# A change to a kernel

A Trainium2 kernel in raw Bass. Each change is traced through the code before it is run; then its result is given, and at the end why.

## The inputs

From the reference program:

~~~python
D_MODEL = 1024
BATCH = 1
SEQ = 512
DEPTH = 1
D_MIX = D_MODEL
HEAD_DIM = 64
ATTN_WIDTH = D_MIX // 2
CONV_WIDTH = D_MIX - ATTN_WIDTH
N_HEADS = ATTN_WIDTH // HEAD_DIM
N_KV_HEADS = 2
GQA_GROUP = N_HEADS // N_KV_HEADS
KV_WIDTH = N_KV_HEADS * HEAD_DIM
N_CONV_GROUPS = CONV_WIDTH // HEAD_DIM
WINDOW = 128
CONV_K = 3
IN_WIDTH = ATTN_WIDTH + 2 * KV_WIDTH + 3 * CONV_WIDTH
N_KEYS = 128
N_EXPERTS = N_KEYS * N_KEYS
PEER_HEADS = 8
PEER_TOPK = 16
D_KEY = 256
D_HALF = D_KEY // 2
PEER_CHUNK = 128
EPS = 1e-6
NEG = -1e30
DEPTH_2 = 2
N_MIXERS = 2
MLA_HEADS = 8
MLA_Q_LORA = 256
MLA_KV_LORA = 256
MLA_NOPE = 128
MLA_ROPE = 64
MLA_V = 128
ROPE_THETA = 10000.0
Q_BLOCK = 128
HGRN_HEADS = 8
HGRN_DK = D_MODEL // HGRN_HEADS
HGRN_DV = D_MODEL // HGRN_HEADS
HGRN_CHUNK = 64
D_FF = ((8 * D_MODEL // 3 + 255) // 256) * 256
D_PLE = 256
LN_EPS = 1e-5
RMS_EPS = 1e-6
DEEPNORM_ALPHA = (2 * DEPTH_2) ** 0.25
DEEPNORM_BETA = (8 * DEPTH_2) ** -0.25
_drawn_inputs = setup_inputs
def setup_inputs(seed=0):
    out = dict(first_inputs(seed))
    for name, value in second_inputs(seed + 1).items():
        if name != "x":
            out[name + "_2"] = value
    return out
def setup_inputs(seed=0):
    import zlib
    import numpy as np
    out = dict(_drawn_inputs(seed))
    spreads = {}
    factors = {'norm1_g': 3.454,
     'b_in': 3.007,
     'attn_sinks': 8.0,
     'attn_out_g': 5.021,
     'conv_out_g': 5.349,
     'b_out': 4.044,
     'norm2_g': 4.016,
     'final_g': 3.237,
     'mla_q_norm_2': 8.0,
     'mla_kv_norm_2': 8.0,
     'hgrn_lb_logits_2': 8.0,
     'hgrn_out_norm_2': 5.839}
    for name, (base, spread) in spreads.items():
        noise = np.random.default_rng([zlib.crc32(name.encode()), seed]).standard_normal(out[name].shape)
        drawn = base * np.exp(spread * noise) if base else spread * noise
        out[name] = __import__('jax').numpy.asarray(drawn.astype(out[name].dtype))
    for name, factor in factors.items():
        out[name] = (out[name] * factor).astype(out[name].dtype)
    return out
~~~

## The kernel

This version passes the check below. Parts that the changes do not touch are left out, as marked.

~~~python
import numpy as np
import concourse.bass as bass
from concourse import mybir
from contextlib import ExitStack
F32 = mybir.dt.float32
F32R = mybir.dt.float32r
U32 = mybir.dt.uint32
I32 = mybir.dt.int32
ALU = mybir.AluOpType
ACT = mybir.ActivationFunctionType
AX = mybir.AxisListType.X
PLANES = 74
P = 128
T = 512
D = 1024
KC = D // P
TB = T // P
RING = 4
SPLIT = 2
# ... lines 20 to 24 left out
EARLY = 18
# ... lines 26 to 45 left out
    for tb in ROUTES[1:]:
# ... lines 47 to 56 left out
ROW_PLANES = (48, 54, 58, 8, 12, 32, 36, 40)
# ... lines 58 to 60 left out
def place_rows():
# ... lines 62 to 65 left out
    while slot < down - 1:
# ... lines 67 to 73 left out
        add = dot + (1 if dot < down else 2)
# ... lines 75 to 86 left out
ROWS_AT = place_rows()
# ... lines 88 to 108 left out
FIRST = {}
# ... lines 110 to 114 left out
PRODUCTS += [("dqkv", 6), ("uv", 8), ("qk", 24), ("w_o", 8), ("ffn_in0", 2 * FF), ("ffn_down0", 8),
             ("ple_proj0", 8), ("ple_gate0", 8), ("hgrn", 32), ("hgrn_o", 8), ("ffn_in1", 2 * FF),
             ("ffn_down1", 8), ("ple_proj1", 8), ("ple_gate1", 8)]
PROD = {}
_p = 0
for _name, _n in PRODUCTS:
    PROD[_name] = _p
    _p += _n
# ... lines 123 to 128 stand in the diff
for _name, _n in NORMS:
    NSQ[_name] = _s0
    _s0 += _n
SPLITS = [("norm1", 8), ("mix", 8), ("norm2", 8), ("x_mla", 8), ("ckv", 2), ("cq", 2), ("o_mla", 8), ("mix0", 8),
          ("ff0", FF), ("p0", 2), ("ffn0", 8), ("x_hgrn", 8), ("o_hgrn", 8), ("mix1", 8), ("ff1", FF), ("p1", 2),
          ("ffn1", 8)]
# ... lines 135 to 156 left out
def build(nc, stream, ada_w, x_in, params, positions, expert_rows, ple_in, out, gate_map, gelu_map):
    with ExitStack() as ctx:
        def sb(name, shape, dt=F32):
            return ctx.enter_context(nc.sbuf_tensor(name, shape, dt))
        def sem(name):
            return ctx.enter_context(nc.semaphore(name))
        ps = ctx.enter_context(nc.psum_tensor("ps", [P, 8, T], F32))
# ... lines 164 to 166 left out
        X = sb("X", [P, KC, T])
# ... lines 168 to 175 left out
        A = sb("A", [P, PLANES, T])
# ... lines 177 to 179 left out
        ones = sb("ones", [P, P])
        pick_halves = sb("pick_halves", [P, 28 + P])
        pick_block = sb("pick_block", [P, P + 96])
# ... lines 183 to 190 left out
        early_root = sb("early_root", [P, len(NORMS) + 1])
# ... lines 192 to 214 left out
        sq_ready = sem("sq_ready")
        sq_used = sem("sq_used")
        root_ready = sem("root_ready")
# ... lines 218 to 220 left out
        scaled_ready = sem("scaled_ready")
        h_ready = sem("h_ready")
# ... lines 223 to 231 stand in the diff
        scores_ready = sem("scores_ready")
        shift_ready = sem("shift_ready")
# ... lines 234 to 303 left out
        def col(name, j=0, n=1):
            return par[:, COL[name] + j:COL[name] + j + n]
        def plane(i):
            return A[:, i, :]
# ... lines 308 to 310 left out
            def do(self, ins):
                ins.then_inc(self.sem, 1)
                self.n += 1
                return self.n
            def wait(self, n=None):
                self.eng.wait_ge(self.sem, self.n if n is None else n)
# ... lines 317 to 319 left out
        ADA_FIRST, ADA_RING, ADA_LAST, ADA_END, ADA_SUMS = 24, 44, 52, 32, (60, 62, 16, 18, 20, 22)
# ... lines 321 to 323 left out
        def ada_planes(g):
            first = ADA_FIRST + 8 * g if g < 4 else ADA_RING + 8 * (g % 2) if g < 8 else ADA_LAST if g < 11 else ADA_END
# ... lines 326 to 355 left out
        FIGURES = 52
        index = A[:, FIGURES, 0:P].bitcast(U32)
# ... lines 358 to 361 left out
        DOWN_BANKS, TURNED_BANKS = (2, 6, 0), (2, 3, 0, 1, 4, 5, 6, 7)
        SUM_PLANES = (62, 24, 26, 28)
        POS_AT, ROPE_AT, ROPE_STEPS, ROPE_EVERY, SIN_AT = 2, 8, 12, 4, 60
        def row_buffer(n):
            first = ROW_PLANES[ROWS_AT[n][1]]
# ... lines 367 to 373 stand in the diff
        SLOTS = 8
        def two(first, h):
            return plane(first + h % 2)
        def out_gate(h):
            return plane((HGT, HGT + 1, HVF + 1)[h % 3])
        def states(h, c):
            first = HSTATE + 2 * (h % 2) + c // 4
# ... lines 381 to 385 left out
        NORM = {}
        NORM.update(norm1=(68, 72), heads=(68, 16), norm2=(68, 72), final=(68, 72),
                    cq=(68, 72), ckv=(68, 73), mix0=(68, 72), ffn0=(68, 72), mix1=(68, 72),
                    ffn1=(68, 72))
        AFTER = {"mix0": "mla", "ffn0": "ffn0", "mix1": "hgrn", "ffn1": "ffn1"}
        eps_col = {1e-6: eps[:, 0:1], 1e-5: eps[:, 1:2]}
        def sm(unit, c, n=1):
# ... lines 393 to 398 stand in the diff
        BLOCKED = ("norm1", "norm2", "final", "ckv", "cq", "mix0", "ffn0", "mix1", "ffn1")
        def by_tb(ap):
            return ap.rearrange("p (b t) -> p b t", b=TB)
        def blocked_rstd(name):
            at = P if name == "cq" else 0
            return ps[:, 4:8, at:at + P]
        RELEASED = ("w_in", "w_out", "w_query", "dqkv", "ffn_in0", "ple_gate0", "ffn_in1", "ple_gate1")
# ... lines 406 to 412 stand in the diff
                return "ckv", KN + 4 * (t // 3) + j
            pair = (0, 0, 1, 2, 0, 3)[t]
# ... lines 415 to 439 left out
        def _(pe):
            mm = nc.tensor.matmul
# ... lines 442 to 450 left out
            def three(out_, left, right, start, stop):
                (lh, ll), (rh, rl) = left, right
                first = mm(out_, lh, rh, start=start, stop=False)
# ... lines 454 to 483 left out
            def linear(name, operand, kb=8, tiles=None, first=0, count=None, mean_of=None, begun=False,
                       fill=lambda: None, ready=None, whole=lambda k: X[:, k, :]):
                t0 = FIRST[tiles or name]
                p0 = p_first = PROD[name] + first
                pad = 8 * -(-kb // 8) if kb > 8 else kb
                n = dict(PRODUCTS)[name] if count is None else count
                body = max(SPLIT, 2 * pad // 8)
                per = body * 8 // pad
                def some(t0, p0, i, np_, released=False, first=True):
                    for q in range(np_):
                        p = p0 + q
                        if q == 0 and released:
                            if first:
                                unsplit(name, ready, whole)
                            continue
                        pe.wait_ge(bank_free, i * per + p + 1)
                        for b in range(kb):
                            s, w = divmod(q * pad + b, 8)
                            if w == 0:
                                tile_in(t0 + s, i * body)
                            wh, wl = (x[(t0 + s) % SPLIT][:, w, :] for x in (whi, wlo))
                            if p == p_first + released:
                                pe.wait_ge(lo_ready, SPL[operand] + b + 1)
                            begun, last = three(ps[:, p % 2, :], (wh, wl), (hi(operand, b), lo(operand, b)), b == 0,
                                                b == kb - 1)
                            if w == 0:
                                begun.then_inc(tiles_started, 1)
                        last.then_inc(product_ready, 1)
                loops = n // per
# ... lines 513 to 526 stand in the diff
                        some(t0, p0, 0, per, released=True, first=not begun)
                    with pe.Fori(int(name in RELEASED), loops) as i:
                        some(t0, p0, i, per)
                    if n > loops * per:
                        some(t0 + loops * body, p0 + loops * per, 0, n - loops * per)
                else:
                    some(t0, p0, 0, n)
            def release(last):
                pe.wait_ge(product_ready, last)
                pe.sem_inc(tiles_started, 1)
# ... lines 537 to 547 stand in the diff
                if g >= 2:
                    pe.wait_ge(root_ready, g - 1)
# ... lines 550 to 560 stand in the diff
                for i in range(i0, i1):
                    c, j = NSQ["heads"] + i, HEADS_ORDER[i]
                    pe.wait_ge(sq_ready, c + 1)
                    mm(ps[:, 7, :], pick_halves[:, 28 - 4 * j:28 + P - 4 * j], plane(NORM["heads"][0] + c % 4),
                       start=i == 0, stop=i == KC - 1).then_inc(sq_used, 1)
            def spread(j):
                pe.wait_ge(rstd_ready, NUMBER["heads"] + 1)
                if j >= 4:
                    pe.wait_ge(scaled_ready, SCALED["heads"] + j - 3)
                mm(ps[:, 4 + j % 4, :], spread_halves[:, j, :], plane(NORM["heads"][1]), start=True, stop=True)\
                    .then_inc(spread_ready, 1)
            def spread_rstd(name):
                pe.wait_ge(rstd_ready, NUMBER[name] + 1)
                for tb in range(TB):
                    row = slice(32 * tb, 32 * tb + 1)
                    mm(blocked_rstd(name)[:, tb, :], ones[row, :], A[row, NORM[name][1], 0:P], start=True, stop=True)\
                        .then_inc(rstd_spread, 1)
            def ada_columns(part):
# ... lines 579 to 588 left out
            def ada_direct(part):
                bank, tiles = ada_bank(part), ada_planes(2 * part + 1)
# ... lines 591 to 919 left out
            for m in range(16):
# ... lines 921 to 935 left out
                for g in range(2):
                    for kb in range(n + 1):
                        last = mm(ps[:, 6, g * P:(g + 1) * P], A[:, VM + 2 * pair + g, kb * P:(kb + 1) * P],
                                  A[:, MPT[m % 2] + g, kb * P:(kb + 1) * P], start=kb == 0, stop=kb == n)
                last.then_inc(o_ready, 1)
            out_part("w_o", "o_mla", 0, 6, 8, 0)
# ... lines 942 to 948 stand in the diff
                    p, t = PROD[f"ple_proj{i}"] + q, FIRST[f"ple_proj{i}"] + q // 4
                    if q % 4 == 0:
                        tile_in(t)
                    pe.wait_ge(bank_free, p + 1)
                    for b in range(2):
                        wh, wl = (x[t % SPLIT][:, q % 4 * 2 + b, :] for x in (whi, wlo))
                        if q == 0:
                            pe.wait_ge(lo_ready, SPL[f"p{i}"] + b + 1)
                        begun, last = three(ps[:, p % 2, :], (wh, wl), (hi(f"p{i}", b), lo(f"p{i}", b)), b == 0, b == 1)
                        if q % 4 == 0 and b == 0:
                            begun.then_inc(tiles_started, 1)
                    last.then_inc(product_ready, 1)
            def ffn_and_ple(i):
                spread_rstd(f"mix{i}")
# ... lines 963 to 970 stand in the diff
                linear(f"ple_gate{i}", f"ffn{i}", ready=lambda k: pe.wait_ge(h_ready, KC * LN[f"ffn{i}"] + k + 1))
            ffn_and_ple(0)
            def hgrn_part(h, part, k0, k1):
                t, p = FIRST["hgrn"] + 4 * h + part, PROD["hgrn"] + 4 * h + part
# ... lines 975 to 987 left out
            def hgrn_first(k0, k1):
                unsplit("hgrn", lambda k: pe.wait_ge(residual_ready, RES["ple0"] + k + 1), lambda k: X[:, k, :], k0, k1)
# ... lines 990 to 1007 left out
            def hgrn_deltas(h):
                if h:
                    pe.wait_ge(state_ready, (NCH - 1) * h)
                for c in range(NCH - 1):
# ... lines 1012 to 1014 left out
                    ins = mm(ps[:, 3 + 2 * odd, w], A[r, HKT, w], A[r, HV + h % 2, w], start=True, stop=True)
# ... lines 1016 to 1050 left out
            for i in range(HEADS + 2):
                a, b, c = i, i - 1, i - 2
                for s in range(SLOTS):
# ... lines 1054 to 1065 left out
                    if c >= 0:
                        if s == 0:
                            hgrn_out(c)
                        if s == 2:
# ... lines 1070 to 1072 left out
                            mm(ps[:, 2, :], ones[:], plane(HSQ), start=True, stop=True).then_inc(hsum_ready, 1)
                    if 0 <= b < HEADS:
# ... lines 1075 to 1079 left out
                        if s == 1:
                            pe.wait_ge(bank_free, 2 + PROD["hgrn"] + 4 * b + VALUE + 1)
# ... lines 1082 to 1084 left out
                            pe.wait_ge(vt_taken, b + 1)
                            hgrn_deltas(b)
                        if s >= 1:
# ... lines 1088 to 1094 stand in the diff
        def _(act):
            fn = nc.scalar.activation
            def take(name, j, out_, func=ACT.Copy, **kw):
                p = PROD[name] + j
                act.wait_ge(product_ready, p + 1)
                fn(out_, ps[:, p % 2, :], func, **kw).then_inc(bank_free, 1)
            def norm(name, src, ready, width, eps):
                squares(name, src, ready)
                root(name, width, eps)
            def squares(name, src, ready):
# ... lines 1105 to 1107 left out
                for j in range(k):
                    c = NSQ[name] + j
                    if c >= 4:
                        act.wait_ge(sq_used, c - 3)
                    ready(j)
                    fn(plane(NORM[name][0] + c % 4), src(j), ACT.Square).then_inc(sq_ready, 1)
            def root(name, width, eps):
                k = SUMMED[name]
                g = NUMBER[name]
                act.wait_ge(sq_used, NSQ[name] + k)
                if name in BLOCKED:
                    fn(A[:, NORM[name][1], 0:P], ps[:, 2 + g % 2, 0:P], ACT.Sqrt, scale=1.0 / width,
                       bias=eps_col[eps]).then_inc(root_ready, 1)
                else:
                    fn(plane(NORM[name][1]), ps[:, 7, :], ACT.Sqrt, scale=1.0 / width, bias=eps_col[eps])\
                        .then_inc(root_ready, 1)
            def high(name, src, ready, func=ACT.Copy, **kw):
                for j in range(dict(SPLITS)[name]):
                    ready(j)
                    fn(hi(name, j), src(j), func, **{k: x(j) for k, x in kw.items()}).then_inc(hi_ready, 1)
# ... lines 1128 to 1162 left out
            def win_exps(u):
# ... lines 1164 to 1170 left out
                for g in range(4):
                    last = fn(pv[:, g, lo:2 * P], ps[:, 2 + g // 2, (g % 2) * 256 + lo:(g % 2) * 256 + 256], ACT.Exp,
                              bias=sm(u, g), accum_out=sm(u, 12 + g))
# ... lines 1174 to 1368 left out
            for b in range(TB):
# ... lines 1370 to 1373 left out
                bank = DOWN_BANKS[b - 1] if b else 4
# ... lines 1375 to 1393 left out
            def take_values(name, at, first):
                for j in range(2 * TB):
                    act.wait_ge(product_ready, PROD[name] + at + j + 1)
                    fn(A[:, first + 4 * (j % 2):first + 4 * (j % 2) + 4, j // 2 * P:j // 2 * P + P],
                       ps[:, j, :].rearrange("p (h e) -> p h e", h=4), ACT.Copy).then_inc(bank_free, 1)
# ... lines 1399 to 1403 left out
            scale = 192 ** -0.5
            def mla_exps(m):
# ... lines 1406 to 1409 left out
                for g in range(2):
                    last = fn(A[:, MPROBS[m % 2] + g, 0:(n + 1) * P], ps[:, 2 + g, 0:(n + 1) * P], ACT.Exp,
                              bias=sm(m, g), scale=scale, accum_out=sm(m, 12 + g))
                last.then_inc(exp_ready, 1)
            def mla_turned(m):
                w = (mla_unit(m)[0] + 1) * P
                fn(A[:, MPT[m % 2]:MPT[m % 2] + 2, 0:w], ps[:, 4:6, 0:w], ACT.Copy).then_inc(pt_taken, 1)
            def mla_out(m):
                n, pair = mla_unit(m)
                fn(A[:, OM + 2 * pair:OM + 2 * pair + 2, n * P:(n + 1) * P],
                   ps[:, 6, 0:2 * P].rearrange("p (c t) -> p c t", c=2), ACT.Copy).then_inc(o_taken, 1)
            def high_pair(pair):
                act.wait_ge(o_taken, UNITS + 4 * pair + 4)
                for j in range(2 * pair, 2 * pair + 2):
                    fn(hi("o_mla", j), plane(OM + j), ACT.Copy).then_inc(hi_ready, 1)
# ... lines 1425 to 1429 left out
            def mla_first():
                for i in range(PAIR_PRODUCTS, PAIR_PRODUCTS + 2):
# ... lines 1432 to 1442 stand in the diff
                    scaled(j)
                    act.wait_ge(scaled_ready, SCALED[name] + j + 1)
# ... lines 1445 to 1453 stand in the diff
                        act.wait_ge(product_ready, i * 4 + p + 1)
                        fn(plane(SG + j), ps[:, p % 2, :], ACT.Silu).then_inc(bank_free, 1)
                        act.wait_ge(product_ready, i * 4 + p + 2)
                        fn(plane(UU + j), ps[:, (p + 1) % 2, :], ACT.Copy).then_inc(bank_free, 1)
                        act.wait_ge(ff_ready, i * 2 + FF * f + j + 1)
# ... lines 1459 to 1470 stand in the diff
                    if j < KC:
                        take(f"ple_gate{f}", j, plane(TMPG + j), ACT.Sigmoid)
                    if f == 0 and j:
                        act.wait_ge(residual_ready, RES["ple0"] + j)
                        fn(hi("x_hgrn", j - 1), X[:, j - 1, :], ACT.Copy).then_inc(hi_ready, 1)
            ffn_and_ple(0)
            for i in range(HEADS + 3):
                a, b, c, d = i, i - 1, i - 2, i - 3
                if 0 <= b < HEADS:
# ... lines 1480 to 1482 left out
                    act.wait_ge(bank_free, 2 + PROD["hgrn"] + 4 * b + OUT_GATE + 1)
# ... lines 1484 to 1487 left out
                    fn(plane(HKT), ps[:, 2, :], ACT.Copy).then_inc(kt_taken, 1)
                if 0 <= c < HEADS:
# ... lines 1490 to 1497 left out
                    fn(plane(HSQ), ps[:, 4, :], ACT.Square).then_inc(hsq_ready, 1)
                    act.sem_inc(intra_taken, 1)
                if 0 <= b < HEADS:
# ... lines 1501 to 1503 left out
                    fn(two(HV, b), ps[:, 2, :], ACT.Copy).then_inc(vt_taken, 1)
                if 0 <= d < HEADS:
                    act.wait_ge(gated_ready, d + 1)
                    fn(hi("o_hgrn", d), two(HO, d), ACT.Copy).then_inc(hi_ready, 1)
                if a < HEADS:
# ... lines 1509 to 1514 left out
                    fn(two(HK, a), ps[:, p % 2, :], ACT.Sigmoid, scale=-1.0).then_inc(bank_free, 1)
                if 0 <= c < HEADS:
# ... lines 1517 to 1519 left out
                    fn(plane(HRS), ps[:, 2, :], ACT.Sqrt, scale=1.0 / P, bias=eps_col[1e-6]).then_inc(hroot_ready, 1)
                if a < HEADS:
# ... lines 1522 to 1532 left out
                    for lv in range(LEVELS):
                        e = a * LEVELS + lv
                        act.wait_ge(gap_ready, e + 1)
                        x = plane(HE + e % (2 * LEVELS))
                        fn(x, x, ACT.Exp).then_inc(gap_exp, 1)
                        if lv == 2:
# ... lines 1539 to 1546 stand in the diff
            v = nc.vector
            own = Steps(dve, dve_step)
            def taken(name, j):
                dve.wait_ge(bank_free, 2 + PROD[name] + j + 1)
            def inverse(name):
                dve.wait_ge(root_ready, NUMBER[name] + 1)
                r = A[:, NORM[name][1], 0:P] if name in BLOCKED else plane(NORM[name][1])
                v.reciprocal(r, r).then_inc(rstd_ready, 1)
            def scaled(name, j, src, gain, dst):
# ... lines 1556 to 1561 stand in the diff
                else:
                    rstd = plane(NORM[name][1])
                    dve.wait_ge(rstd_ready, NUMBER[name] + 1)
                v.scalar_tensor_tensor(out=dst, in0=src, scalar=gain, in1=rstd, op0=ALU.mult, op1=ALU.mult)\
                    .then_inc(scaled_ready, 1)
            def low(name, j, src, shift=None):
                dve.wait_ge(hi_ready, SPL[name] + j + 1)
                h = hi(name, j).bitcast(F32)
                if shift is None:
                    ins = v.tensor_tensor(lo(name, j), src, h, ALU.subtract)
                else:
                    ins = v.scalar_tensor_tensor(out=lo(name, j), in0=src, scalar=shift, in1=h, op0=ALU.add,
                                                 op1=ALU.subtract)
                ins.then_inc(lo_ready, 1)
# ... lines 1576 to 1591 left out
            t0, t1, t2 = small[:, 32:40], small[:, 40:48], small[:, 48:56]
# ... lines 1593 to 1610 left out
            def ada_accumulate(g, k0=0, k1=4):
                part, half = divmod(g, 2)
                tiles = ada_planes(g)
                total = ada_partial(part)
# ... lines 1615 to 1618 left out
                for k in range(k0, k1):
# ... lines 1620 to 1623 left out
                    if c == 0:
                        ins = v.tensor_scalar(total, tiles[:, k, :], cs[:, c:c + 1], None, ALU.mult)
                    else:
                        ins = v.scalar_tensor_tensor(out=total, in0=tiles[:, k, :], scalar=cs[:, c:c + 1], in1=total,
# ... lines 1628 to 1997 left out
            scale = 192 ** -0.5
            def mla_shift(m):
# ... lines 2000 to 2006 left out
                v.tensor_scalar(sm(m, 0, 2), sm(m, 0, 2), -scale, None, ALU.mult).then_inc(shift_ready, 1)
# ... lines 2008 to 2024 left out
                if m in ROTATING:
                    rotate(ROTATING[m])
# ... lines 2027 to 2061 stand in the diff
                layer_norm(f"mix{f}", "ln_mix_g", "ln_mix_b")
                ff_hi, ff_lo = parts[f"ff{f}"]
                with dve.Fori(0, FF // 2) as i:
                    for j in range(2):
                        dve.wait_ge(bank_free, i * 4 + 2 + PROD[f"ffn_in{f}"] + 2 * j + 2)
                        v.tensor_tensor(gated[:, j, :], plane(SG + j), plane(UU + j), ALU.mult).then_inc(ff_ready, 1)
# ... lines 2068 to 2073 left out
                dve.wait_ge(h_ready, KC * LN[f"mix{f}"] + KC)
                residual(f"ffn_down{f}", TMPD, f"ffn{f}")
                layer_norm(f"ffn{f}", "ln_ffn_g", "ln_ffn_b")
                dve.wait_ge(h_ready, KC * LN[f"ffn{f}"] + KC)
                def add_ple(j):
# ... lines 2079 to 2081 left out
                    v.tensor_tensor(X[:, j, :], X[:, j, :], plane(TMPP + j), ALU.add).then_inc(residual_ready, 1)
# ... lines 2083 to 2126 left out
            def keep_pairs(h, lv):
# ... lines 2128 to 2131 left out
                if lv == 0:
                    if h >= 2:
                        dve.wait_ge(intra_ready, h - 1)
                    ins = v.tensor_tensor(kept, pairs, mask.unsqueeze(1).broadcast_to([P, TB, P]), ALU.mult)
                else:
                    dve.wait_ge(masked_ready, u)
                    ins = v.copy_predicated(kept, mask.bitcast(U32).unsqueeze(1).broadcast_to([P, TB, P]), pairs)
# ... lines 2139 to 2204 left out
        def _(pool):
# ... lines 2206 to 2227 left out
            def split(slot, n, i=0, held=True):
# ... lines 2229 to 2233 left out
                g.tensor_scalar(h[:], raw[:], 1.0, 0.0, ALU.mult, ALU.add).then_inc(whi_ready, 1)
                pool.wait_ge(whi_ready, i * RING + n + 1)
                g.tensor_tensor(rest[:], raw[:], h[:].bitcast(F32), ALU.subtract).then_inc(split_ready, 1)
            def loaded(n):
                pool.wait_ge(weights_loaded[n % RING], 16 * (n // RING + 1))
# ... lines 2239 to 2244 stand in the diff
                    with pool.Fori(0, loops) as i:
                        for n in range(n0, n0 + RING):
                            split(n % RING, n, i)
                for n in range(n0 + loops * RING, n1):
# ... lines 2249 to 2282 left out
            done = 3
            for name in UNSPLIT[1:]:
# ... lines 2285 to 2287 left out
                if name == "dqkv":
                    begun = tile_at(ROWS_AT[0][GATHER]) + 1
                    split_tiles(done, FIRST["up"] + begun)
                    for t in range(begun, NKEY + 2):
                        split((FIRST["up"] + t) % RING, FIRST["up"] + t)
                        for slot in range(UP_SLOTS):
                            if tile_at(slot) + 1 == t:
                                for row in rows_at(slot, GATHER):
                                    gather(row)
                    for m in range(NKEY):
                        if m + 2 < NKEY:
                            low_weights(FIRST["down"] + m + 2)
                        for row in rows_at(UP_SLOTS + m, GATHER):
                            gather(row)
# ... lines 2302 to 2309 stand in the diff
                if name == "dqkv":
                    for j in (0, 2, 4):
                        pool.wait_ge(sq_ready, NSQ["final"] + j + 2)
                        total, other = (plane(NORM["final"][0] + (NSQ["final"] + j + k) % 4) for k in range(2))
                        g.tensor_tensor(total, total, other, ALU.add).then_inc(pairs_added, 1)
# ... lines 2315 to 2335 left out
            done = FIRST["hgrn_o"] + 2
            for name in ("ffn_in1", "ple_gate1"):
# ... lines 2338 to 2344 stand in the diff
        @block.sync
        def _(sp):
# ... lines 2347 to 2352 left out
            sp.dma_start(X[:], x_in).then_inc(x_loaded, 16)
# ... lines 2354 to 2365 left out
            def refills(n0, n1):
                loops = (n1 - n0) // RING
# ... lines 2368 to 2397 left out
            done = FIRST["keys"] + RING + 2
            for name in UNSPLIT[3:]:
                refills(done, FIRST[name] + RING)
                refill_unsplit(name)
                done = FIRST[name] + RING + 1
# ... lines 2403 to 2426 left out
        at = 768 + P * j
# ... lines 2428 to 2492 left out
~~~

## The check

Each version is built for the chip and then run in the instruction-level simulator with its race detector on. The run must end, and the outputs must be finite and agree with the reference within bounds. A version can fail by a data race, a semaphore race, a deadlock, NaN or inf, wrong values, a read of memory that it has not written, or a refusal by the build. The simulator fills memory that was never written with NaN and refuses most reads of bytes that still belong to an earlier tile.

## Change 1, to the kernel above

~~~diff
--- before.py
+++ after.py
@@ -123,6 +123,7 @@
 NORMS = [("norm1", KC), ("heads", KC), ("norm2", KC), ("final", KC), ("ckv", 2), ("cq", 2), ("mix0", KC), ("ffn0", KC),
          ("mix1", KC), ("ffn1", KC)]
 SUMMED = dict(NORMS)
+FIRST_MEAN = 5
 NUMBER = {_name: _i for _i, (_name, _) in enumerate(NORMS)}
 NSQ = {}
 _s0 = 0
@@ -223,9 +224,19 @@
         residual_ready = sem("residual_ready")
         mean_ready = sem("mean_ready")
         total_ready = sem("total_ready")
-        squares_added = sem("squares_added")
+        deviations_ready = sem("deviations_ready")
+        late_ready = sem("late_ready")
+        ln_squares = sem("ln_squares")
+        ln_added = sem("ln_added")
+        ln_summed = sem("ln_summed")
+        shift_sums = sem("shift_sums")
+        shift_taken = sem("shift_taken")
+        shift_spread = sem("shift_spread")
+        shift_copied = sem("shift_copied")
+        recentered = sem("recentered")
+        pool_recentered = sem("pool_recentered")
+        variance_ready = sem("variance_ready")
         pairs_added = sem("pairs_added")
-        centered_ready = sem("centered_ready")
         shifted_ready = sem("shifted_ready")
         v_turned = sem("v_turned")
         v_taken = sem("v_taken")
@@ -367,7 +378,7 @@
             return A[:, first:first + 4, :].rearrange("p a t -> p (a t)")
         DOWN, COS, SIN, ANG, POS, CQN, CKN, QN, QR, QS, KN, VM, OM = 16, 64, 65, 66, 62, 27, 29, 40, 48, 52, 56, 0, 8
         MPROBS, MPT = (16, 18), (68, 70)
-        TMPO, CENTER, SG, UU, TMPD, TMPG, TMPP, PRAW = 40, 56, 16, 18, 0, 40, 48, 66
+        TMPO, SG, UU, TMPD, TMPG, TMPP, PRAW = 40, 16, 18, 0, 40, 48, 66
         HQ, HLF, HK, HVF, HG, HKH, HKT, HV, HGT, HE, HM, HMASK = 16, 18, 20, 22, 24, 26, 27, 28, 30, 32, 44, 46
         HSTATE, HO, HSQ, HRS = 48, 52, 54, 55
         FORGET, VALUE, OUT_GATE, QUERY = range(4)
@@ -393,6 +404,16 @@
             return small[:, 64 + 16 * (unit % 2) + c:64 + 16 * (unit % 2) + c + n]
         TOTAL, SQUARES = 72, 73
         LN = {"mix0": 0, "ffn0": 1, "mix1": 2, "ffn1": 3}
+        OF_RESIDUAL = {"mla": "mix0", "ffn0": "ffn0", "hgrn": "mix1", "ffn1": "ffn1"}
+        CENTER = {"mix0": 56, "ffn0": 8, "mix1": 24, "ffn1": 8}
+        SQ_PLANES = {"mix0": 68, "ffn0": 68, "mix1": 16, "ffn1": 68}
+        LATE = {"mix0": 30, "ffn0": 66, "mix1": 20, "ffn1": 66}
+        SHIFT = 64
+        RECENTERED, ON_POOL = (0, 1, 2, 4, 6), (3, 5, 7)
+        shift_rows, shift_square, variance = (A[:, TOTAL, a * P:(a + 1) * P] for a in (1, 2, 3))
+        shift_all = ps[:, 4:8, P:2 * P]
+        def ln_square(name, j):
+            return plane(SQ_PLANES[name] + j % 4) if j else plane(SQUARES)
         spread_halves = A[:, PQ:PQ + 2, :].rearrange("p a (j m) -> p (a j) m", m=P)
         SCALED = NSQ
         PACKED = {"heads": pick_halves}
@@ -406,7 +427,6 @@
         UNSPLIT = ("w_in", "w_out", "w_query", "dqkv", "ffn_in0", "ple_gate0", "hgrn", "ffn_in1", "ple_gate1")
         RES = {"w_out": 0, "peer": 8, "mla": 16, "ffn0": 24, "ple0": 32, "hgrn": 40, "ffn1": 48, "ple1": 56}
         WIN_ORDER = (0, 2, 1, 3)
-        RESIDUALS = ("mla", "ffn0", "hgrn", "ffn1")
         def qk_product(i):
             t, j = divmod(i, 4)
             if t % 3 == 1:
@@ -513,14 +533,11 @@
                 if mean_of:
                     if not begun:
                         some(t0, p0, 0, per)
-                    with pe.Fori(1, loops) as i:
+                    with pe.Fori(1, loops - 1) as i:
                         some(t0, p0, i, per)
-                    pe.wait_ge(total_ready, 1 + list(RESIDUALS).index(mean_of))
-                    mm(ps[:, 4, :], ones[:], plane(TOTAL), start=True, stop=False)
-                    pe.wait_ge(residual_ready, RES[mean_of] + KC)
-                    mm(ps[:, 4, :], ones[:], X[:, KC - 1, :], start=False, stop=True).then_inc(mean_ready, 1)
-                    if mean_of in ("mla", "hgrn"):
-                        busy(3, 2)
+                    pe.wait_ge(total_ready, 1 + LN[OF_RESIDUAL[mean_of]])
+                    mm(ps[:, 4, :], ones[:], plane(TOTAL), start=True, stop=True).then_inc(mean_ready, 1)
+                    some(t0 + (loops - 1) * body, p0 + (loops - 1) * per, 0, per)
                     fill()
                 elif loops > 1:
                     if name in RELEASED:
@@ -537,11 +554,27 @@
             def busy(bank, n):
                 for _ in range(n):
                     mm(ps[:, bank, P:T], ident[:], scan_keep[:, P:T], start=True, stop=True)
-            def block_sums(name, src, first, last):
+            def block_sums(name, src, first, last, bank=None):
                 for tb in range(TB):
-                    done = mm(ps[:, 2 + NUMBER[name] % 2, 0:P], pick_block[:, 96 - 32 * tb:96 + P - 32 * tb],
+                    done = mm(ps[:, bank or 2 + NUMBER[name] % 2, 0:P], pick_block[:, 96 - 32 * tb:96 + P - 32 * tb],
                               src[:, tb * P:(tb + 1) * P], start=first and tb == 0, stop=last and tb == TB - 1)
                 return done
+            def ln_sums(name):
+                i = LN[name]
+                pe.wait_ge(ln_added, (KC - 2) * (i + 1))
+                block_sums(name, plane(SQUARES), True, False)
+                pe.wait_ge(late_ready, i + 1)
+                block_sums(name, plane(LATE[name]), True, False, bank=5)
+                pe.wait_ge(deviations_ready, KC * (i + 1))
+                block_sums(name, plane(CENTER[name] + KC - 1), False, True, bank=5).then_inc(shift_sums, 1)
+                pe.wait_ge(ln_squares, KC * (i + 1))
+                block_sums(name, ln_square(name, KC - 1), False, True).then_inc(ln_summed, 1)
+            def spread_shift(name):
+                pe.wait_ge(shift_taken, LN[name] + 1)
+                for tb in range(TB):
+                    row = slice(32 * tb, 32 * tb + 1)
+                    mm(shift_all[:, tb, :], ones[row, :], shift_rows[row, :], start=True, stop=True)\
+                        .then_inc(shift_spread, 1)
             def sums(name):
                 k = SUMMED[name]
                 g = NUMBER[name]
@@ -550,11 +583,6 @@
                 for j in range(k):
                     c = NSQ[name] + j
                     squares = plane(NORM[name][0] + c % 4)
-                    if name in LN and j >= 4:
-                        if j % 2 == 0:
-                            pe.wait_ge(squares_added, 2 * LN[name] + j // 2 - 1)
-                            block_sums(name, squares, False, j == k - 2).then_inc(sq_used, 2)
-                        continue
                     pe.wait_ge(sq_ready, c + 1)
                     block_sums(name, squares, j == 0, j == k - 1).then_inc(sq_used, 1)
             def head_sums(i0, i1):
@@ -942,7 +970,8 @@
             out_part("w_o", "o_mla", 1, 4, 8, 4)
             linear("w_o", "o_mla", mean_of="mla", begun=True)
             release(PROD["w_o"] + 8)
-            sums("mix0")
+            ln_sums("mix0")
+            spread_shift("mix0")
             busy(3, 2)
             def ple_products(i, q0, q1):
                 for q in range(q0, q1):
@@ -963,8 +992,10 @@
                 busy(3, 2)
                 linear(f"ffn_in{i}", f"mix{i}", ready=lambda k: pe.wait_ge(h_ready, KC * LN[f"mix{i}"] + k + 1))
                 linear(f"ffn_down{i}", f"ff{i}", kb=FF, mean_of=f"ffn{i}", fill=lambda: ple_products(i, 0, 1))
-                sums(f"ffn{i}")
-                ple_products(i, 1, 3)
+                ln_sums(f"ffn{i}")
+                ple_products(i, 1, 2)
+                spread_shift(f"ffn{i}")
+                ple_products(i, 2, 3)
                 spread_rstd(f"ffn{i}")
                 ple_products(i, 3, 8)
                 release(PROD[f"ple_proj{i}"] + 8)
@@ -1088,7 +1119,8 @@
                             hgrn_pairs(b, s - 1)
             linear("hgrn_o", "o_hgrn", mean_of="hgrn", begun=True)
             release(PROD["hgrn_o"] + 8)
-            sums("mix1")
+            ln_sums("mix1")
+            spread_shift("mix1")
             busy(3, 2)
             ffn_and_ple(1)
         @block.scalar
@@ -1432,11 +1464,32 @@
                     take_qk(i)
             attention(UNITS, 16, mla_exps, mla_turned, mla_out, mla_extra, mla_first)
             high_pair(3)
-            for j in range(KC):
-                take("w_o", j, plane(TMPO + j))
+            def take_residual(stage, tmp, name, fill=lambda: None):
+                i, g = LN[name], NUMBER[name]
+                def square(j):
+                    if j > 4:
+                        act.wait_ge(ln_added, (KC - 2) * i + j - 4)
+                    act.wait_ge(deviations_ready, KC * i + j + 1)
+                    fn(ln_square(name, j), plane(CENTER[name] + j), ACT.Square).then_inc(ln_squares, 1)
+                for j in range(KC):
+                    take(stage, j, plane(tmp + j))
+                    if j == FIRST_MEAN:
+                        fn(early_root[:, g:g + 1], ones[:, 0:1], ACT.Sqrt)
+                        for m in range(FIRST_MEAN):
+                            square(m)
+                    if j == KC - 2:
+                        for m in range(FIRST_MEAN, KC - 1):
+                            square(m)
+                fill()
+                square(KC - 1)
+            take_residual("w_o", TMPO, "mix0")
             def layer_norm(name, g, b, rooted=lambda: None, scaled=lambda j: None):
                 i = LN[name]
-                norm(name, lambda j: plane(CENTER + j), lambda j: act.wait_ge(centered_ready, KC * i + j + 1), D, 1e-5)
+                act.wait_ge(variance_ready, i + 1)
+                fn(A[:, NORM[name][1], 0:P], variance, ACT.Sqrt, scale=1.0 / D, bias=eps_col[1e-5]).then_inc(root_ready, 1)
+                act.wait_ge(shift_spread, TB * (i + 1))
+                fn(plane(SHIFT).rearrange("p (b t) -> p b t", b=TB), shift_all, ACT.Copy, scale=-1.0 / D)\
+                    .then_inc(shift_copied, 1)
                 rooted()
                 bias = [col(b, KC * int(name[-1]) + j) for j in range(KC)]
                 for j in range(KC):
@@ -1445,9 +1498,8 @@
                     fn(X[:, j, :], X[:, j, :], ACT.Identity, bias=bias[j]).then_inc(h_ready, 1)
                 high(name, lambda j: X[:, j, :], lambda j: act.wait_ge(h_ready, KC * i + j + 1))
             def ffn_and_ple(f):
-                act.wait_ge(residual_ready, RES[AFTER[f"mix{f}"]] + KC)
+                layer_norm(f"mix{f}", "ln_mix_g", "ln_mix_b")
                 act.dma_start(A[:, PRAW:PRAW + 2, :], ple_in[f]).then_inc(p_loaded, 16)
-                layer_norm(f"mix{f}", "ln_mix_g", "ln_mix_b")
                 with act.Fori(0, FF // 2) as i:
                     for j in range(2):
                         p = PROD[f"ffn_in{f}"] + 2 * j
@@ -1459,12 +1511,10 @@
                         fn(parts[f"ff{f}"][0][:, bass.ds(i * 2 + j, 1), :], gated[:, j:j + 1, :], ACT.Copy)\
                             .then_inc(hi_ready, 1)
                 high(f"p{f}", lambda j: plane(PRAW + j), lambda j: act.wait_ge(p_loaded, 16 * (f + 1)))
-                for j in range(KC):
-                    take(f"ffn_down{f}", j, plane(TMPD + j))
                 def take_ple(j0, j1):
                     for j in range(j0, j1):
                         take(f"ple_proj{f}", j, plane(TMPP + j))
-                take_ple(0, 1)
+                take_residual(f"ffn_down{f}", TMPD, f"ffn{f}", lambda: take_ple(0, 1))
                 layer_norm(f"ffn{f}", "ln_ffn_g", "ln_ffn_b", lambda: take_ple(1, 3),
                            lambda j: take_ple(2 + j, 3 + j) if j in (1, 2, 3, 4, 5) else None)
                 for j in range(KC + 1):
@@ -1539,8 +1589,7 @@
                             if a >= 3:
                                 act.wait_ge(gated_ready, a - 2)
                             take("hgrn", 4 * a + OUT_GATE, out_gate(a))
-            for j in range(KC):
-                take("hgrn_o", j, plane(TMPO + j))
+            take_residual("hgrn_o", TMPO, "mix1")
             ffn_and_ple(1)
         @block.vector
         def _(dve):
@@ -1556,6 +1605,10 @@
                 if name in BLOCKED:
                     rstd, src, dst = blocked_rstd(name), by_tb(src), by_tb(dst)
                     dve.wait_ge(rstd_spread, TB * (BLOCKED.index(name) + 1))
+                    if name in LN and j in ON_POOL:
+                        dve.wait_ge(pool_recentered, len(ON_POOL) * LN[name] + ON_POOL.index(j) + 1)
+                    elif name in LN:
+                        dve.wait_ge(recentered, len(RECENTERED) * LN[name] + RECENTERED.index(j) + 1)
                 elif name in PACKED:
                     rstd = ps[:, 4 + j % 4, :]
                     dve.wait_ge(spread_ready, KC * list(PACKED).index(name) + j + 1)
@@ -2027,35 +2080,75 @@
             for j in range(6, KC):
                 low("o_mla", j, plane(OM + j))
             def residual(stage, tmp, to):
-                total = plane(TOTAL)
+                name = OF_RESIDUAL[to]
+                i = LN[name]
+                total, squares = plane(TOTAL), plane(SQUARES)
+                def deviation(j):
+                    dve.wait_ge(mean_ready, i + 1)
+                    dve.wait_ge(residual_ready, RES[to] + j + 1)
+                    v.scalar_tensor_tensor(out=plane(CENTER[name] + j), in0=ps[:, 4, :], scalar=-1.0 / (P * FIRST_MEAN),
+                                           in1=X[:, j, :], op0=ALU.mult, op1=ALU.add).then_inc(deviations_ready, 1)
+                def add_square(j):
+                    dve.wait_ge(ln_squares, KC * i + j + 1)
+                    if j > 1:
+                        dve.wait_ge(ln_added, (KC - 2) * i + j - 1)
+                    v.tensor_tensor(squares, squares, ln_square(name, j), ALU.add).then_inc(ln_added, 1)
                 for j in range(KC):
                     taken(stage, j)
                     v.scalar_tensor_tensor(out=X[:, j, :], in0=X[:, j, :], scalar=ALPHA, in1=plane(tmp + j),
                                            op0=ALU.mult, op1=ALU.add).then_inc(residual_ready, 1)
-                    if 1 <= j < KC - 1:
+                    if 1 <= j < FIRST_MEAN:
                         dve.wait_ge(residual_ready, RES[to] + j + 1)
                         own.wait()
                         ins = v.tensor_tensor(total, X[:, 0, :] if j == 1 else total, X[:, j, :], ALU.add)
-                        if j < KC - 2:
+                        if j < FIRST_MEAN - 1:
                             own.do(ins)
                         else:
                             ins.then_inc(total_ready, 1)
+                    if j == FIRST_MEAN:
+                        for m in range(FIRST_MEAN + 1):
+                            deviation(m)
+                        for m in range(1, 4):
+                            add_square(m)
+                    elif j > FIRST_MEAN:
+                        deviation(j)
+                    if j == KC - 2:
+                        for m in range(4, KC - 1):
+                            add_square(m)
+                        dve.wait_ge(deviations_ready, KC * i + KC - 1)
+                        v.tensor_tensor(plane(LATE[name]), plane(CENTER[name] + FIRST_MEAN),
+                                        plane(CENTER[name] + FIRST_MEAN + 1), ALU.add).then_inc(late_ready, 1)
             def layer_norm(name, gain, bias):
                 i = LN[name]
-                dve.wait_ge(mean_ready, i + 1)
-                dve.wait_ge(residual_ready, RES[AFTER[name]] + KC)
-                for j in range(KC):
-                    v.scalar_tensor_tensor(out=plane(CENTER + j), in0=ps[:, 4, :], scalar=-1.0 / D, in1=X[:, j, :],
-                                           op0=ALU.mult, op1=ALU.add).then_inc(centered_ready, 1)
-                for j in (4, 6):
-                    c = NSQ[name] + j
-                    dve.wait_ge(sq_ready, c + 2)
-                    total = plane(NORM[name][0] + c % 4)
-                    v.tensor_tensor(total, total, plane(NORM[name][0] + c % 4 + 1), ALU.add).then_inc(squares_added, 1)
+                dve.wait_ge(shift_sums, i + 1)
+                v.tensor_copy(shift_rows, ps[:, 5, 0:P]).then_inc(shift_taken, 1)
+                own.do(v.scalar_tensor_tensor(out=shift_square, in0=ps[:, 5, 0:P], scalar=-1.0 / D, in1=ps[:, 5, 0:P],
+                                              op0=ALU.mult, op1=ALU.mult))
+                own.wait()
+                dve.wait_ge(ln_summed, i + 1)
+                v.tensor_tensor(variance, shift_square, ps[:, 2 + NUMBER[name] % 2, 0:P], ALU.add)\
+                    .then_inc(variance_ready, 1)
+                def recenter(j):
+                    dve.wait_ge(shift_spread, TB * (i + 1))
+                    dve.wait_ge(deviations_ready, KC * i + j + 1)
+                    c = by_tb(plane(CENTER[name] + j))
+                    v.scalar_tensor_tensor(out=c, in0=shift_all, scalar=-1.0 / D, in1=c, op0=ALU.mult, op1=ALU.add)\
+                        .then_inc(recentered, 1)
+                def scale(j):
+                    scaled(name, j, plane(CENTER[name] + j), col(gain, KC * int(name[-1]) + j), X[:, j, :])
+                recenter(0)
                 inverse(name)
-                dve.wait_ge(centered_ready, KC * (i + 1))
-                for j in range(KC):
-                    scaled(name, j, plane(CENTER + j), col(gain, KC * int(name[-1]) + j), X[:, j, :])
+                recenter(1)
+                scale(0)
+                recenter(2)
+                scale(1)
+                scale(2)
+                recenter(4)
+                scale(3)
+                scale(4)
+                recenter(6)
+                for j in range(5, KC):
+                    scale(j)
                 for j in range(KC):
                     low(name, j, X[:, j, :])
             def ffn_and_ple(f):
@@ -2239,6 +2332,13 @@
                 pool.wait_ge(split_ready, n)
                 pool.sem_inc(whi_ready, 1)
                 pool.sem_inc(split_ready, 1)
+            def recenter(name):
+                i = LN[name]
+                pool.wait_ge(shift_copied, i + 1)
+                for j in ON_POOL:
+                    pool.wait_ge(deviations_ready, KC * i + j + 1)
+                    c = plane(CENTER[name] + j)
+                    g.tensor_tensor(c, c, plane(SHIFT), ALU.add).then_inc(pool_recentered, 1)
             def split_tiles(n0, n1):
                 loops = (n1 - n0) // RING
                 if loops:
@@ -2302,8 +2402,12 @@
                 else:
                     split_tiles(done, n)
                 loaded(n)
+                if name == "ple_gate0":
+                    recenter("ffn0")
                 split((n + 1) % RING, n + 1)
                 done = n + 2
+                if name == "ffn_in0":
+                    recenter("mix0")
                 if name != "hgrn":
                     split((n + 2) % RING, n + 2, held=False)
                     done = n + 3
@@ -2338,7 +2442,11 @@
                 n = FIRST[name]
                 split_tiles(done, n)
                 loaded(n)
+                if name == "ple_gate1":
+                    recenter("ffn1")
                 split((n + 1) % RING, n + 1)
+                if name == "ffn_in1":
+                    recenter("mix1")
                 split((n + 2) % RING, n + 2, held=False)
                 done = n + 3
             split_tiles(done, NTILES)
~~~

### Trace

1. The hunks, in order.
- `FIRST_MEAN = 5`; eleven semaphores added, `squares_added` and `centered_ready` removed.
- `CENTER`, `SQ_PLANES` and `LATE` become per-layer plane tables. `SHIFT` is plane 64. `shift_rows`, `shift_square` and `variance` are columns P..4P of plane 72. `shift_all` is banks 4..7, columns P..2P.
- PE: the mean matmul moves ahead of the last product group. `ln_sums` (bank 2 or 3, and bank 5) and `spread_shift` are new.
- ACT: `take_residual`, a new root, and a copy of the shift.
- DVE: deviations, square additions, `recenter`, and a new order of scaling.
- Pool: `recenter` for chunks 3, 5 and 7, at four places.

2. Arithmetic. TOTAL gathers X0..X4: `1 <= j < FIRST_MEAN` gives j=1..4, and j=4 increments `total_ready`. The deviation subtracts the sum over P*5 = 640 channels, so d0..d4 add to zero. The true shift sum S is therefore d5+d6+d7. `LATE` holds d5+d6 and PE adds d7 in bank 5. Variance is sum(d²) - S²/D, then scale 1/D. Recentering subtracts S/D. The algebra is exact.

3. Product groups. For `w_o` and `hgrn_o`, body=2, per=2, loops=4. For `ffn_down`, kb=22, pad=24, body=6, per=2, loops=4. `Fori(1, 3)` issues products 2..5; the explicit call issues 6 and 7 at tile t0+3*body, so none is lost. Does PE wait on something behind itself? `total_ready` needs only product 4, already issued. No cycle.

4. ACT against DVE. After take 5, ACT squares 0..4, and DVE writes deviations 0..5 after `taken(5)`. Additions 1..3 wait `ln_squares` 2..4, which arrive. After take 6, squares 5 and 6 wait `ln_added` 1 and 2. Additions 4..6 wait `ln_squares` 5..7. Square 7 waits addition 3 and deviation 8. The layer totals are 6 additions, 8 squares and 8 deviations, matching the multipliers KC-2 and KC. In the FFN the fill takes PLE product 0, which PE issues before `ln_sums`; this closes too.

5. Square planes for base 68: chunk 1→69, 2→70, 3→71, 4→68, 5→69, 6→70, 7→71. Chunk 5 overwrites chunk 1 only after addition 1. Chunk 7 waits addition 3, the reader of 71. Chunk 0 is plane 73, and each in-place addition waits the previous `ln_added`. PE starts on 73 after six additions.

6. Plane 72. DVE overwrites TOTAL with `shift_rows` after `shift_sums`, behind the mean matmul on PE. The trailing `own.do` and `own.wait` cover `shift_square` before `variance` reads it. The root writes columns 0..P, disjoint from the shift rows. The next TOTAL follows DVE's waits on `root_ready`, `shift_spread` and `rstd_spread`.

7. Counters after dropping `norm`. `sq_ready` and `sq_used` no longer advance for the LN layers. The printed users of those counters are the earlier norms, whose offsets precede mix0. `SCALED = NSQ` still receives eight `scaled_ready` per LN layer, and `root_ready` still gets one. No number shifts.

8. Is the recentering complete before scaling? DVE recenters 0, 1, 2, 4, 6, the order of `RECENTERED`. Scale 6 waits 5i+5; scales 3, 5 and 7 wait 3i+1..3i+3 from Pool. Pool waits `shift_copied` and the matching deviation, and its adds are SBUF only. ACT's copy carries -1/D, so Pool's ADD has the right sign.

9. Pool position. In `ple_gate0`, Pool recenters before splitting tile n+1. The needed `ple_proj` tiles were split by `split_tiles(done, n)`. PE reaches `spread_shift` after PLE product 1, whose bank is freed by ACT's take of `ffn_down` 7. ACT copies the shift before taking products 1 and 2, and PE has only product 2 before `spread_rstd`. Product 2 needs take 0, done in the fill. No cycle.

10. Legality of the shift square: `in0=ps[:, 5, 0:P]` and `in1=ps[:, 5, 0:P]` are both PSUM tensors. The Trainium skill's PSUM page says VectorE reads the second as zeros and reports no error. On silicon the S²/D term would vanish. Does that fail here? S/D is the gap between a 640-channel and a 1024-channel mean; for roughly independent channels its square is near 0.06% of the variance, so the root moves by about 0.03%. Whether the builder refuses or the simulator zeroes the operand is not shown. This remains a risk rather than a certain fault.

11. Bank sharing. `shift_taken` fires on the copy, while the following square still reads bank 5, columns 0..P. `spread_shift` can then write bank 5, columns P..2P. Likewise `recenter(1)` and ACT's copy read columns P..2P of banks 4..7 while `spread_rstd` may write 0..P. The PSUM page makes this a collision per bank and quadrant, whatever the columns. The bytes are disjoint, so an address-based detector sees nothing. The untouched `blocked_rstd` places cq at column P of the same banks, a layout that suggests column separation was accepted; the deciding schedule is left out. The concern stays open as the main alternative.

12. Plane reuse. mix1 takes 16..19, 20 and 24..31 after `hgrn_o` product 5, which needs every head output. ffn uses 66 after the DVE low parts and the waited ACT high parts of PRAW. SHIFT 64 replaces COS after the rotations. The `parts` placement is left out and cannot be tested for 8..15 and 30. `early_root[:, g:g+1]` has a column per norm.

13. Bank accumulation. The squares group and the late group are in different banks, so starting one leaves the other's bits alone. Each group has one start and one stop, and `spread_shift` starts only after `shift_taken`. No partial sum is lost.

14. Weighing. Counts, order and algebra close. The riskiest new access is the double PSUM read of bank 5 beside `spread_shift`; by address it closes through `shift_sums`, `shift_taken` and disjoint columns. A bank-level race report is the next likeliest outcome, then refusal of the two PSUM operands. A pass is the moderate forecast.

Verdict before the run: it passes the check (chance of passing: 60 in 100).

### Result

The version was refused by the build.

~~~text
AssertionError: scalar_tensor_tensor: in0 and in1 cannot both be in PSUM; an instruction reads at most one non-scalar input from PSUM (copy one to SBUF first)
  line 1594, in build: @block.vector
  line 2178, in _: ffn_and_ple(0)
  line 2155, in ffn_and_ple: layer_norm(f"mix{f}", "ln_mix_g", "ln_mix_b")
  line 2125, in layer_norm: own.do(v.scalar_tensor_tensor(out=shift_square, in0=ps[:, 5, 0:P], scalar=-1.0 / D, in1=ps[:, 5, 0:P],
~~~

## Trying a fix

Step 10 names it: the message's in0 and in1 are the two reads of `ps[:, 5, 0:P]` behind `shift_square`, first traced from `ffn_and_ple(0)`. The repair must take the operand from SBUF; `shift_rows` already holds that copy, once `shift_taken` reaches `i + 1`.

~~~diff
--- before.py
+++ after.py
@@ -2123,5 +2123,6 @@
                 dve.wait_ge(shift_sums, i + 1)
                 v.tensor_copy(shift_rows, ps[:, 5, 0:P]).then_inc(shift_taken, 1)
-                own.do(v.scalar_tensor_tensor(out=shift_square, in0=ps[:, 5, 0:P], scalar=-1.0 / D, in1=ps[:, 5, 0:P],
+                dve.wait_ge(shift_taken, i + 1)
+                own.do(v.scalar_tensor_tensor(out=shift_square, in0=shift_rows, scalar=-1.0 / D, in1=shift_rows,
                                               op0=ALU.mult, op1=ALU.mult))
                 own.wait()
~~~

The square now reads SBUF columns P..2P of plane 72 and writes 2P..3P. The added wait follows its own producer, so it cannot block, and PE only reads those rows. No counter changes. Reading bank 5 only in the copy also removes its overlap with `spread_shift`. The other new vector operations pair PSUM with SBUF. The remaining risk is a race or plane conflict in left-out lines, which the build refusal could have hidden. Chance of passing: 75 in 100.

The patched version failed with a data race.

~~~text
PsumBankConflict: PSUM bank conflict (core 0): DVE READ(ps) and the earlier Activation READ(ps) both use PSUM bank 4, partitions 0-31, and nothing orders them: the earlier instruction is Activation instruction #2030 and engine DVE is only synchronized with Activation instructions through #2028. Two engines may not access one 2048-byte PSUM bank within the same 32-partition quadrant at the same time, reads included and whether or not their bytes overlap (here partitions 0-127 on Activation and 0-127 on DVE): the bank is one single-ported RAM per partition and the hardware does not arbitrate. On trn2 the NEFF runs to completion and NRT reports TRAINIUM_NC_ERROR_TYPE_PSUM_COLLISION (NRT_EXEC_COMPLETED_WITH_ERR, code 1004), a colliding read can return corrupted data and a colliding Activation or DVE write is mostly dropped; measured for every pairing of a PE write, an Activation read or write and a DVE read or write in one block, clean across quadrants and across banks. Order the two with a semaphore wait, or put them on different banks. (neuron-cc's scheduler fences such pairs, in a pas
~~~

### A second try, on top of the first

The first fault is gone: the build accepts the square, and a race that the refusal hid now shows. The message, cut at its end, names two reads of bank 4: Activation #2030 and a DVE read synchronized only through #2028. By the printed order these are likely the ACT copy of `shift_all`, and `recenter(0)`, with the Sqrt as #2029. Both wait only for `shift_spread`, and `ln_summed` orders DVE no further than the last square. The change set this off with its two readers of banks 4..7. Step 11 saw the same slip against PE: `recenter(1)` may read while `spread_rstd` writes after `rstd_ready`. A wait in `recenter` alone would leave that. DVE should therefore read `plane(SHIFT)` after `shift_copied`, as Pool does, which also puts the copy before `inverse`.

~~~diff
--- before.py
+++ after.py
@@ -2131,9 +2131,8 @@
                     .then_inc(variance_ready, 1)
                 def recenter(j):
-                    dve.wait_ge(shift_spread, TB * (i + 1))
+                    dve.wait_ge(shift_copied, i + 1)
                     dve.wait_ge(deviations_ready, KC * i + j + 1)
-                    c = by_tb(plane(CENTER[name] + j))
-                    v.scalar_tensor_tensor(out=c, in0=shift_all, scalar=-1.0 / D, in1=c, op0=ALU.mult, op1=ALU.add)\
-                        .then_inc(recentered, 1)
+                    c = plane(CENTER[name] + j)
+                    v.tensor_tensor(c, c, plane(SHIFT), ALU.add).then_inc(recentered, 1)
                 def scale(j):
                     scaled(name, j, plane(CENTER[name] + j), col(gain, KC * int(name[-1]) + j), X[:, j, :])
~~~

ACT becomes the only reader of `shift_all`, after all four spreads. `recenter(0)` waits for its copy before `inverse`, so `spread_rstd` writes behind it. The copy carries -1/D, so the add keeps value and sign, and it waits on nothing that DVE does later. Plane 64 is rewritten behind the scaled outputs. Another bank pair or a plane reuse in left-out lines may still be hidden. Chance of passing: 77 in 100.

The patched version passed the check.

The run confirms the two patches together; the build accepting the square was shown earlier, and the patched version was not run on a chip. The second patch cures the race. It gives up the overlap of DVE's `recenter(0)` with ACT's copy, and DVE's direct reads of `shift_all`. Two slips: new additions such as `squares` with `ln_square` are all SBUF, not PSUM paired with SBUF, and `recenter` waited for `deviations_ready` too, not "only for `shift_spread`".

## Why change 1 failed

A VectorE `scalar_tensor_tensor`, the instruction here, may read at most one non-scalar input from PSUM. The message states the rule, and the Trainium skill's PSUM page agrees for VectorE. It is applied while the vector block is built, so semaphore order and values play no part. Before the change, the mean was subtracted with one operand in bank 4 and the other in `X`, and the layer norm squared only planes in SBUF.

The second fault was one of order. Two engines may not use one PSUM bank in the same 32-partition quadrant unless something orders them, and two reads count. Before the change no engine but DVE read banks 4 to 7 for a layer norm, and PE wrote `blocked_rstd` there only after `rstd_ready`. The change gave ACT a read of the same banks and let DVE go on reading `shift_all` there after `inverse`, with no wait that held back PE's `spread_rstd`. With the copy in `plane(SHIFT)` as the one source, ACT reads first, `recenter(0)` waits for it, and PE's `spread_rstd` comes after both.

On a chip. The build refuses this version, so no program exists and nothing reaches a chip.

The trace in hindsight. Step 10 quoted the right operands and the right rule, then turned to how small S²/D is and left the refusal as "not shown". The check lists "a refusal by the build" among the failures, and a refusal does not depend on values, so the size of the term decided nothing.

Step 1 miscounted: the diff adds twelve semaphores, not eleven.

Step 11 stated the bank rule rightly but supposed a detector that goes by address. The second run shows that it goes by bank and quadrant, reads included, so disjoint columns settled nothing. The step also missed the pair of DVE's `recenter(0)` and ACT's copy, which both read `shift_all` with no wait between them. Step 14 closed the bank 5 access only by address. Under the bank rule it stayed open, since the square comes after the `shift_taken` increment. Step 14 also said that the order closes, which the unordered reads of bank 4 disprove.

The patched version closes these: the square leaves PSUM, and every DVE `recenter` reads `plane(SHIFT)` after `shift_copied`. No run reported the PE overlap with `recenter(1)` by itself.

To carry over. When a change adds a two-tensor arithmetic instruction on VectorE, such as `scalar_tensor_tensor`, check where both tensor operands live; two in PSUM are refused by the build, however small the term computed from them. Then order every pair of engines that share a PSUM bank and quadrant, two readers included.
